# A change to a kernel

A Trainium2 kernel in raw Bass. Each change is traced through the code before it is run; then its result is given, and at the end why.

## The inputs

From the reference program:

~~~python
D_MODEL = 1024
BATCH = 1
SEQ = 256
DEPTH = 2
N_A_LAYERS = DEPTH // 2
N_B_LAYERS = DEPTH - N_A_LAYERS
PLE_DIM = 256
SSM_DIM = D_MODEL
SSM_GROUP_DIM = 16
SSM_GROUPS = SSM_DIM // SSM_GROUP_DIM
SSM_STATE = 64
SSM_CHUNK = 128
N_HEADS = 8
HEAD_DIM = 64
Q_BLOCK = 128
REL_BUCKETS = 32
REL_MAX_EXACT = REL_BUCKETS // 2
REL_MAX_DIST = 128
D_FF = 2816
CONV_WIDTH = 3
NEG_INF = -1e30
EPS = 1e-6
A_HEADS = 8
A_KV_HEADS = 2
A_WIDTH = A_HEADS * HEAD_DIM
A_KV_WIDTH = A_KV_HEADS * HEAD_DIM
IDX_HEADS = 4
IDX_DIM = 64
IDX_SCALE = (IDX_HEADS * IDX_DIM) ** -0.5
TOPK_MAX = 256
POOL_WINDOWS = (2, 4, 8, 16)
POOL_GROUP = 128
POOL_WIDTH = POOL_GROUP * len(POOL_WINDOWS)
EVEN_MIX_WIDTH = A_WIDTH + POOL_WIDTH
EVEN_IN_COLS = A_WIDTH + 2 * A_KV_WIDTH + IDX_HEADS * IDX_DIM + IDX_DIM + IDX_HEADS + POOL_WIDTH
C_HEADS = 16
C_WIDTH = C_HEADS * HEAD_DIM
D_FF_2 = -(-8 * D_MODEL // (3 * 256)) * 256
N_EVEN = (DEPTH + 1) // 2
N_ODD = DEPTH // 2
def setup_inputs(seed=0):
    out = dict(first_inputs(seed))
    for name, value in second_inputs(seed + 1).items():
        if name != "x":
            out[name + "_2"] = value
    return out
def setup_inputs(seed=0):
    import zlib
    import numpy as np
    out = dict(_drawn_inputs(seed))
    spreads = {}
    factors = {'ssm_norm': 3.835,
     'ssm_lambda_re': 8.0,
     'lambda_q1': 3.418,
     'lambda_k1': 4.62,
     'lambda_q2': 2.94,
     'lambda_k2': 4.326,
     'ple_norm': 3.691,
     'ev_q_norm_g_2': 8.0,
     'ev_k_norm_g_2': 8.0}
    for name, (base, spread) in spreads.items():
        noise = np.random.default_rng([zlib.crc32(name.encode()), seed]).standard_normal(out[name].shape)
        drawn = base * np.exp(spread * noise) if base else spread * noise
        out[name] = __import__('jax').numpy.asarray(drawn.astype(out[name].dtype))
    for name, factor in factors.items():
        out[name] = (out[name] * factor).astype(out[name].dtype)
    return out
~~~

## The kernel

This version passes the check below. Parts that the changes do not touch are left out, as marked.

~~~python
import math
from contextlib import ExitStack
import numpy as np
import concourse.bass as bass
from concourse import mybir
P = 128
D = 1024
T = 256
KT = D // P
TT = T // P
FF = 2816
STEPS = FF // (2 * P)
GROUPS, GDIM, STATE = 64, 16, 64
# ... lines 14 to 23 left out
RING = 6
SPLIT = 3
QUARTERS = 4
STAGES = [("w_in", 4), ("glu", 8), ("ffn0", 3 * STEPS), ("ple0", 5), ("kvq", 12), ("wo", 4),
          ("ffn1", 3 * STEPS), ("ple1", 5), ("evin", 7), ("evout", 4), ("ffn2", 3 * STEPS),
          ("qkv", 12), ("out", 4), ("ffn3", 3 * STEPS)]
START, BANK, N_SLOTS, _u = {}, {}, 0, 0
for _name, _n in STAGES:
# ... lines 32 to 41 stand in the diff
COLS, _c = {}, 0
for _name, _n in [("gain", len(GAINS) * KT), ("conv", 2 * 22 * 8), ("dskip", KT), ("qk", 2),
                  ("subln", 1), ("evqk", 2), ("lam", 4), ("pscale", 4), ("ones", P),
                  ("ident", P)]:
    COLS[_name] = (_c, _c + _n)
    _c += _n
N_COLS = _c
MIX = 15264
# ... lines 50 to 60 left out
class Count:
    def __init__(self, sem):
        self.sem, self.n, self.i, self.per = sem, 0, None, 0
# ... lines 64 to 67 left out
    def leave(self, turns):
        assert self.n - self.base == self.per, (self.n - self.base, self.per)
        self.n, self.i = self.base + self.per * turns, None
class Counts:
# ... lines 72 to 77 left out
    def up(self, ins, name):
        c = self.of(name)
        c.n += 1
        ins.then_inc(c.sem, 1)
# ... lines 82 to 84 left out
    def tell(self, name):
        c = self.of(name)
        c.n += 1
        self.eng.sem_inc(c.sem, 1)
    def wait(self, name, k=1):
        c = self.of(name)
        c.n += k
        self.eng.wait_ge(c.sem, c.value())
# ... lines 93 to 96 left out
    def leave(self, turns):
        for name in self.looped:
            self.of(name).leave(turns)
def program(nc, a, out):
# ... lines 101 to 103 left out
    with ctx:
        def sb(name, shape, dt=f32):
            return ctx.enter_context(nc.sbuf_tensor(name, shape, dt))
        ring = sb("ring", [P, RING, 2048])
        with nc.sbuf_tensor("s5_work", [P, 2, SPLIT, 2048], f32) as s5_work:
            pass
        w_hi = sb("w_hi", [P, SPLIT, 2048], f32r)
        w_lo = sb("w_lo", [P, SPLIT, 2048], f32r)
        x = sb("x", [P, KT, T])
        sq = sb("sq", [P, KT, T])
        par = sb("par", [P, N_COLS])
        rstd = sb("rstd", [P, T])
        tok = sb("tok", [P, 4])
        little = sb("little", [P, 8])
        with nc.sbuf_tensor("mix_r", [P, MIX], f32r) as mix_r:
            pass
# ... lines 120 to 126 stand in the diff
        aux = [side[:, i] for i in range(2)]
        eps, neg_lam, sub_g, lam_e = little[:, 0:1], little[:, 1:2], little[:, 2:3], little[:, 3:5]
        def pcol(name, lo=0, n=None):
            s, e = COLS[name]
            return par[:, s + lo:(s + lo + n) if n else e]
        ident, ones = pcol("ident"), pcol("ones")
        def gain(name, m):
            return pcol("gain", GAIN[name] * KT + m, 1)
        sems = {}
        def sem(name):
            if name not in sems:
                sems[name] = ctx.enter_context(nc.semaphore(name))
            return sems[name]
        ring_full = [sem(f"ring_full{i}") for i in range(RING)]
        DMAS = ["par", "x", "s5_par", "s5_mat", "s5_c", "s5_t", "pe0", "pe1", "bias_oh", "bias_w",
                "bias_r", "halves", "causal", "stickmask", "outd"]
        dma = {n: sem(f"dma_{n}") for n in DMAS}
        def carve(*sizes):
            at, views = 0, []
            for shape in sizes:
# ... lines 147 to 152 left out
                views.append(v)
# ... lines 154 to 166 left out
        s_craw, s_cn = halves(flat(s_cs)[:, 2048:4096]), halves(flat(s_sn)[:, 2048:3072], GDIM)
        s_t0, s_t1 = halves(flat(s_sn)[:, 3072:4096], GDIM), halves(ring[:, 0, 0:1024], GDIM)
        s_bt, s_bn = halves(ring[:, 5]), halves(ring[:, 0, 1024:2048], GDIM)
        s_ab = s_in[:, 0].rearrange("p k (a b) -> p k a b", b=32)
        def own(v, h):
            return v[STATE * h:STATE * h + STATE], slice(GDIM * h, GDIM * h + GDIM)
# ... lines 173 to 203 left out
        def hi(name):
            return opnd[SET[name]][:, 0]
        def lo(name):
            return opnd[SET[name]][:, 1]
        block = ctx.enter_context(nc.Block())
        @block.sync
        def _(sp):
            def load(r, slot):
                sp.dma_start(ring[:, r], a["stream"][slot].rearrange("a p n -> (a p) n")).then_inc(ring_full[r], 16)
# ... lines 213 to 219 left out
            def steady(first, turns):
                with sp.Fori(0, turns) as i:
                    for r in range(RING):
                        sp.wait_ge(sem("w_ready"), i * RING + (first - RING + r + 1))
                        load(r, bass.ds(i * RING + (first + r), 1))
            def listed(first, end):
                for s in range(first, end):
                    sp.wait_ge(sem("w_ready"), s - RING + 1)
                    load(s % RING, slice(streamed(s), streamed(s) + 1))
            first = START["qkv"] // RING * RING
            after = first + 3 * RING
            steady(RING, first // RING - 1)
            listed(first, after)
# ... lines 233 to 240 left out
        def _(pool):
            c = Counts(pool, sem)
            def low_part(s, k=0):
                c.wait("w_hi_ready")
                r, b = (s + k) % RING, (s + k) % SPLIT
                for q in range(QUARTERS):
                    cols = slice(q * 2048 // QUARTERS, (q + 1) * 2048 // QUARTERS)
                    ins = nc.gpsimd.tensor_tensor(w_lo[:, b, cols], ring[:, r, cols], w_hi[:, b, cols].bitcast(f32),
                                                  ALU.subtract)
                c.up(ins, "w_ready")
# ... lines 251 to 253 left out
            c.up(nc.gpsimd.memset(s_r[:, :, 0:1], 0.0), "s5_zero")
            for n in range(KT):
                z, m = s_z[:, n % 2], s_m[:, n % 2]
                c.wait("s5_prod", 2)
                if n:
                    c.wait("s5_p", 3)
# ... lines 260 to 266 stand in the diff
                turns = (end - first) // RING
                with pool.Fori(0, turns) as i:
                    c.enter(i, w_hi_ready=RING, w_ready=RING)
                    for k in range(RING):
                        low_part(first, k)
                    c.leave(turns)
                for s in range(first + turns * RING, end):
                    low_part(s)
            low_parts(START["glu"] + SPLIT, START["evout"] + SPLIT)
            c.wait("pool_in", 2)
            src, dst = e_u, e_pb
            for g in range(4):
                wdt = 2 ** g
                c.up_and_wait(nc.gpsimd.tensor_tensor(dst[:, g:, 16:], src[:, g:, 16:], src[:, g:, 16 - wdt:16 + T - wdt],
                                                      ALU.add), "pool_step")
                src, dst = dst, e_pa if g % 2 == 0 else e_pb
# ... lines 283 to 285 left out
                     "pool_step")
            pool.wait_ge(sem("pool_step"), c.of("pool_step").value())
            c.up(nc.gpsimd.tensor_tensor(e_cnt, e_cnt, e_u[:, :, 16:], ALU.subtract), "pooled")
            low_parts(START["evout"] + SPLIT, N_SLOTS)
        @block.scalar
# ... lines 291 to 301 stand in the diff
                while ahead[0] <= min(s, N_SLOTS - 1):
                    high_part(ahead[0])
                    ahead[0] += 1
            def new_operand(name, squares=True):
                for m in range(KT):
                    if squares:
                        c.up(A(sq[:, m], x[:, m], ACT.Square), "sq_ready")
                    c.up(A(hi(name)[:, m], x[:, m], ACT.Copy, scale=gain(name, m)), "hi_ready")
            def from_psum(name, m, src, buf, scale=1.0):
                b = buf[:, m % 2]
                if m >= 2:
                    act.wait_ge(sem("lo_ready"), KT * UNIT[name] + m - 1)
                c.up_and_wait(A(b, src, ACT.Copy, scale=scale), "act_step")
                c.up(A(hi(name)[:, m], b, ACT.Copy), "hi_ready")
            def rms(tokens=False):
                nc.scalar.preload_act_table_set("natural_log_exp_and_others")
                c.wait("ssq")
                c.up_and_wait(A(rstd[:], aux[1][:, 0:T], ACT.Ln, scale=1.0 / D, bias=eps), "act_step")
                c.up(A(rstd[:], rstd[:], ACT.Exp, scale=-0.5), "rstd")
                if tokens:
                    c.up_and_wait(A(tok[:, 2:4], aux[0][:, 0:2], ACT.Ln, scale=1.0 / D, bias=eps), "act_step")
                    c.up(A(tok[:, 2:4], tok[:, 2:4], ACT.Exp, scale=-0.5), "rstd_tok")
            act.dma_start(s_prep, a["s5_par"]).then_inc(dma["s5_par"], 16)
            act.dma_start(s_tmat, a["tmat"]).then_inc(dma["s5_t"], 16)
            act.wait_ge(dma["s5_par"], 16)
            w = s_small
            c.up(A(w[:, 0], s_prep[:, 2], ACT.Exp), "dt")
            c.wait("s5_mu")
            c.up(A(w[:, 8], w[:, 1], ACT.Exp), "mag")
            c.up(A(batch_order(w[:, 9]), pair_order(w[:, 1]), ACT.Exp, scale=2.0), "mag")
            c.wait("s5_turn")
            c.up(A(w[:, 6], w[:, 4], ACT.Sin, scale=TWO_PI), "s5_sc")
            c.up(A(w[:, 7], w[:, 4], ACT.Sin, scale=TWO_PI / 2), "s5_sc")
            act.wait_ge(dma["par"], 16)
            act.wait_ge(dma["x"], 16)
# ... lines 337 to 365 stand in the diff
                c.up_and_wait(A(s_cs[:, q], s_sn[:, q], ACT.Sin, scale=TWO_PI / 2), "s5_sin")
                c.up(A(s_sn[:, q], s_sn[:, q], ACT.Sin, scale=TWO_PI), "s5_sin")
                c.up_and_wait(A(s_cs[:, q], s_cs[:, q], ACT.Square), "s5_sin")
                c.up(A(s_cs[:, q], s_cs[:, q], ACT.Copy, scale=-2.0, bias=1.0), "s5_tables")
            def decay(n):
                if n:
                    c.wait("s5_scan", 2)
# ... lines 373 to 378 stand in the diff
                c.wait("s5_ab_ps")
                c.up(A(s_in[:, 0, r], acc[:, 2 * r:2 * r + 2].rearrange("p a b -> p (a b)"), ACT.Copy), "s5_ab_sb")
            c.wait("k0_ps")
            act.wait_ge(sem("s5_zero"), 2)
            for q in range(4):
                r = slice(32 * q, 32 * q + 32)
                c.up(A(s_k0[r, :, r], side[r, 0, 0:T].rearrange("p (m c) -> p m c", c=32), ACT.Copy), "k0_sb")
            s5_tables(2)
            s5_tables(3)
            def s5_act(m):
# ... lines 389 to 391 left out
                c.up(A(hi("s5")[:, m], b, ACT.Copy), "hi_ready")
# ... lines 393 to 398 left out
            high_parts_to(START["glu"] + 1)
            s5_act(KT - 2)
            s5_act(KT - 1)
            high_parts_to(START["glu"] + 2)
            def operand_tile(name, m):
                c.wait("x_ready")
                c.up(A(sq[:, m], x[:, m], ACT.Square), "sq_ready")
                c.up(A(hi(name)[:, m], x[:, m], ACT.Copy, scale=gain(name, m)), "hi_ready")
            for m in range(KT):
                s = START["glu"] + m
                high_parts_to(s + 2)
                act.wait_ge(sem("mm_done"), s + 1)
                c.up(A(f_gg[:, 0], up[m % 2][:, 1], ACT.Sigmoid), "gated")
                if m == KT - 1:
                    high_parts_to(s + 3)
                operand_tile("ffn0", m)
            def ffn(l, end):
                S = START[f"ffn{l}"]
                def tile(parity, part):
# ... lines 418 to 420 left out
                    c.up(A(opnd[1][:, 0, 2 * parity + part], h_ps, ACT.Copy), "h_hi")
                def slot(k, i=None):
                    if i is None:
                        high_parts_to(S + k + 3)
                    else:
                        high_part(S + k + 3, i)
                    j, part = (0, k) if k < 2 else ((k + 1) // 3, (k - 2) % 3)
                    if part != 2:
                        tile(j % 2, part)
                high_parts_to(S + 2)
                rms()
                for k in range(8):
                    slot(k)
                turns = 4 if end else 3
                with act.Fori(0, turns) as i:
                    c.enter(i, g_ready=4, gated=4, h_raw=4, h_hi=4, w_hi_ready=6)
                    for k in range(8, 14):
                        slot(k, i)
                    c.leave(turns)
                ahead[0] = S + 11 + 6 * turns
                for k in range(8 + 6 * turns, 32):
                    slot(k)
                if end:
                    high_parts_to(S + 34)
                    for m in range(KT):
                        operand_tile(end, m)
            def pe_operand(l):
                act.wait_ge(dma[f"pe{l}"], 16)
                for k in range(2):
                    c.up(A(opnd[1][:, 0, 6 + k], f_pe[:, k], ACT.Copy), "pe_hi")
            def ple(l, ends):
                S = START[f"ple{l}"]
                high_parts_to(S + 3)
                rms()
                for g in range(4):
# ... lines 456 to 458 left out
                    high_parts_to(S + g + 4)
                    for m in (2 * g, 2 * g + 1):
                        operand_tile(ends[0], m)
                for name in ends[1:]:
                    new_operand(name, squares=False)
            def residual(name, S):
                for m in range(KT):
                    high_parts_to(S + m // 2 + (3 if m >= 6 else 2))
                    operand_tile(name, m)
            def head_norms(n, count, raw, sqb, sq_r, first, banks):
                if n < count:
                    if n >= 2:
                        act.wait_ge(sem("qk_ready"), first + n - 1)
                    c.wait("hn_raw")
                    c.up_and_wait(A(sqb[:, n % 2], raw[:, n % 3], ACT.Square), "act_step")
                    if n:
                        act.wait_ge(sem("hn_ssq"), first + n)
                    c.up(A(sq_r[:, 0], sqb[:, n % 2], ACT.Copy), "hn_sq")
                if 1 <= n <= count:
# ... lines 478 to 480 left out
                    act.wait_ge(dve_read, first + n)
                    c.up_and_wait(A(b, banks[(n - 1) % 2], ACT.Ln, scale=1.0 / HD, bias=eps), "hn_ln")
                    c.up(A(b, b, ACT.Exp, scale=-0.5), "hn_rstd")
            def softmax_exp(n, lbuf, st):
# ... lines 485 to 487 left out
                for e in range(2):
                    L = lbuf[:, b].rearrange("p (c k) -> p c k", c=2)[:, e, 0:nk]
                    c.up(A(L, L, ACT.Exp, bias=st[:, 40 + 2 * b + e:41 + 2 * b + e],
                           accum_out=st[:, 44 + 2 * b + e:45 + 2 * b + e]), "exps")
            def attn_copy(n, at, per):
                nk = n % 2 + 1
                c.wait("at_ps")
                src = up[n % 2][:].rearrange("p a t -> p (a t)").rearrange("p (j k q) -> p j k q", j=per, k=4 // per)
                for j in range(per):
                    t = (n // 2) % 2
                    dst = at[:, per * t + j].rearrange("p (k q) -> p k q", k=2)[:, 0:nk, (n % 2) * P:(n % 2) * P + P]
                    c.up(A(dst, src[:, j, 0:nk], ACT.Copy), "at_sb")
            act.dma_start(f_pe[:, 0:2], a["p0"]).then_inc(dma["pe0"], 16)
            pe_operand(0)
            ffn(0, "ple0")
# ... lines 503 to 521 left out
            for n in range(2 * HEADS + 10):
# ... lines 523 to 527 left out
                if n % 2 and 9 <= n < 2 * HEADS + 9:
                    h = (n - 9) // 2
                    c.wait("o_ssq")
                    c.up_and_wait(A(d_q[:, h], aux[h % 2][:, T:2 * T], ACT.Ln, scale=1.0 / P, bias=eps), "o_ln")
# ... lines 532 to 539 left out
                if n == 0:
                    head_norms(8, 8, d_tmp, d_sq, d_sq_r, 0, [aux[0], aux[1]])
            residual("ffn1", START["wo"])
            act.dma_start(f_pe[:, 0:2], a["p1"]).then_inc(dma["pe1"], 16)
            pe_operand(1)
            ffn(1, "ple1")
            ple(1, ["even"])
            S = START["evin"]
            high_parts_to(S + 2)
# ... lines 549 to 553 left out
            rms(True)
            e_relu = e_at.rearrange("p a b -> p (a b)").rearrange("p (q h k) -> p q h k", q=2, h=4)
            for n in range(3 + 1):
                high_parts_to(S + (3, 5, 6, 8)[n])
                if n in (1, 2):
                    nk = P * n
                    c.wait("idx_ps")
                    c.up(A(e_relu[:, n - 1, :, 0:nk], acc[:, 0:4, 0:nk], ACT.Relu), "idx_relu")
                if n == 0:
                    act.wait_ge(dma["halves"], 32)
                    c.up(A(e_half_r, e_half, ACT.Copy), "half_r")
                head_norms(n, 3, e_tmp, e_sq, e_sq_r, 8, [aux[0], aux[1]])
            high_parts_to(S + 9)
            for n in range(8 + 5):
# ... lines 568 to 571 left out
                if n >= 6 and n % 2 == 0:
                    c.wait("pv")
                    h = n // 2 - 3
                    from_psum("mixed", h, aux[h % 2][:, 0:T], e_out)
            for m in range(4):
                c.wait("pool_ps")
                from_psum("mixed", 4 + m, acc[:, m, 0:T], e_out, pcol("pscale", m, 1))
            residual("ffn2", START["evout"])
            ffn(2, "odd")
            S = START["qkv"]
            high_parts_to(S + 2)
# ... lines 583 to 585 left out
            rms(True)
            for t in range(STICK_HALVES):
                if t % 2 == 0:
                    high_parts_to(S + min(t // 2, 12) + 2)
                p = stick_pair(t - 3)
                if p is not None:
# ... lines 592 to 594 left out
                    c.up(A(k_a[:, p % 2], k_z[:, p % 3], ACT.Exp), "a_sb")
                p = stick_pair(t - 1)
                if p is not None:
                    c.wait("z_abs")
                    b = k_t[:, p % 2]
                    c.up_and_wait(A(b, b, ACT.Exp, scale=-1.0), "act_step")
                    c.up(A(b, b, ACT.Ln, bias=1.0), "log1p")
                p = stick_pair(t - 4)
                if p is not None:
                    act.wait_ge(sem("stick_pv"), p + 1)
                    from_psum("stick", p, aux[p % 2][:, 0:T], k_out)
# ... lines 606 to 608 left out
        def _(dve):
# ... lines 610 to 613 left out
            def low_tile(name, m, squares=True):
                c.wait("hi_ready")
                c.up(V.scalar_tensor_tensor(lo(name)[:, m], x[:, m], gain(name, m), hi(name)[:, m].bitcast(f32),
                                            ALU.mult, ALU.subtract), "lo_ready")
                if squares:
                    add_square(m)
            def low_of(name, m, buf):
                c.wait("hi_ready")
                c.up(V.tensor_tensor(lo(name)[:, m], buf[:, m % 2], hi(name)[:, m].bitcast(f32), ALU.subtract),
                     "lo_ready")
# ... lines 624 to 632 left out
            c.up(V.memset(eps, EPS), "eps")
# ... lines 634 to 648 left out
            c.tell("s5_turn")
# ... lines 650 to 656 left out
            def w_low(s):
                c.wait("w_hi_ready")
                c.up(TTo(w_lo[:, s % SPLIT], ring[:, s % RING], w_hi[:, s % SPLIT].bitcast(f32), ALU.subtract), "w_ready")
            def evacuate(s):
                dve.wait_ge(sem("mm_done"), START["w_in"] + s + 1)
                dst = sq[:, 2 * s:2 * s + 2].rearrange("p a (s j) -> p a s j", s=2)
# ... lines 663 to 668 stand in the diff
                step(TTo(s_t1, src, g1, ALU.mult))
                for h in range(2):
                    t0, t1 = own(s_t0, h)[0], own(s_t1, h)[0]
                    (d0, cols), (d1, _) = own(dst0, h), own(dst1, h)
                    c.up(TTo(d0[:, :, cols], t0[:, 0], t1[:, 1], op0), name)
                    c.up(TTo(d1[:, :, cols], t1[:, 0], t0[:, 1], op1), name)
                dve.wait_ge(sem(name), c.of(name).value())
            def turns(g):
                q = slice(8 * g, 8 * g + 8)
                step(TTo(s_cs[:, q], s_tmat.unsqueeze(1).broadcast_to([P, 8, P]),
                         w[:, 5, q].unsqueeze(2).broadcast_to([P, 8, P]), ALU.mult))
# ... lines 680 to 689 stand in the diff
            also(V.tensor_scalar(w[:, 16], w[:, 16], -2.0, 1.0, ALU.mult, ALU.add))
            step(TTo(w[:, 11], w[:, 6], w[:, 8], ALU.mult))
            also(TTo(w[:, 10], w[:, 16], w[:, 8], ALU.mult))
            step(TTo(w[:, 19], w[:, 11], li, ALU.mult))
            also(STT(w[:, 18], w[:, 10], -1.0, lr, ALU.add, ALU.mult))
            step(TTo(w[:, 2], w[:, 11], lr, ALU.mult))
# ... lines 696 to 700 left out
            step(TTo(w[:, 13], w[:, 2], w[:, 17], ALU.mult))
            also(TTo(w[:, 2], w[:, 12], w[:, 11], ALU.mult))
            also(TTo(w[:, 19], w[:, 13], w[:, 11], ALU.mult))
            step(TTo(w[:, 3], w[:, 13], w[:, 10], ALU.mult))
            also(TTo(w[:, 14], w[:, 18], w[:, 19], ALU.subtract))
            step(TTo(w[:, 15], w[:, 2], w[:, 3], ALU.add))
# ... lines 707 to 717 stand in the diff
            c.wait("lam_exp")
            step(TTo(neg_lam, little[:, 4:5], little[:, 3:4], ALU.subtract))
# ... lines 720 to 726 stand in the diff
            complex_product(s5_cm[:, 0, 1], s5_cm[:, 1, 1], s_cn, 14, 15, ALU.subtract, ALU.add, "s5_cm")
            evacuate(2)
            turns(2)
            turns(3)
            w_low(START["glu"])
            evacuate(3)
            def both(table, n):
                return table[:, 4 * n:4 * n + 4].unsqueeze(1).broadcast_to([P, 2, 4, P])
            def s5_products(n):
# ... lines 736 to 741 left out
                bu = acc[:, 2 * b:2 * b + 2].rearrange("p e (i k t) -> p k (e i) t", i=2, k=2)
# ... lines 743 to 757 left out
                z, sn = s_z[:, b], s_sn[:, 4 * n:4 * n + 4]
                c.up(TTo(s_pc[:, b], both(s_cs, n), z, ALU.mult), "s5_p")
                c.up(STT(s_ps[:, b, 0], z[:, 0], -1.0, sn, ALU.mult, ALU.mult), "s5_p")
                c.up(TTo(s_ps[:, b, 1], z[:, 1], sn, ALU.mult), "s5_p")
            def y_bank(m):
                return up[m % 2][:, 0] if m % 4 < 2 else side[:, m % 2, 0:T]
            def s5_output(m):
                dve.wait_ge(sem("s5_y"), 2 * (m // 2) + 2)
                if m >= 2:
                    dve.wait_ge(sem("lo_ready"), KT + m - 1)
                c.up(STT(by_parity(s_y[:, m % 2]), sq[:, m].rearrange("p (s j) -> p s j", s=2), pcol("dskip", m, 1),
                         y_bank(m).rearrange("p (s j) -> p s j", s=2), ALU.mult, ALU.add), "s5_ysum")
            def s5_low(m):
                c.wait("hi_ready")
                c.up(TTo(lo("s5")[:, m], s_y[:, m % 2], hi("s5")[:, m].bitcast(f32), ALU.subtract), "lo_ready")
            dve.wait_ge(sem("s5_zero"), 2)
            s5_products(0)
            for n in range(KT):
                if n + 1 < KT:
# ... lines 777 to 785 left out
            w_low(START["glu"] + 1)
# ... lines 787 to 790 left out
            for m in range(KT):
                c.wait("gated")
                step(V.tensor_tensor(f_h[:, 0], up[m % 2][:, 0], f_gg[:, 0], ALU.mult))
                c.tell("up_free")
                c.up_and_wait(V.tensor_tensor(x[:, m], x[:, m], f_h[:, 0], ALU.add), "x_ready")
                if m:
                    low_tile("ffn0", m - 1)
            low_tile("ffn0", KT - 1)
            def ffn(l, end):
# ... lines 800 to 805 left out
                def tile(s, k, u, i, n, parity, part):
                    dve.wait_ge(sem("mm_done"), s + k + 1 if i is None else i * 6 + (s + k + 1))
# ... lines 808 to 824 left out
                    else:
                        over_rms(side[:, :, 0:T], u)
                        c.tell("g_ready")
                    c.wait("gated")
                    c.up_and_wait(V.tensor_tensor(h_ps, f_gg[:, 0], val_ps, ALU.mult), "h_raw")
                    hh, hl = opnd[1][:, 0, 2 * parity + part], opnd[1][:, 1, 2 * parity + part]
# ... lines 831 to 833 left out
                for j in range(3):
                    for part in range(2):
                        s = S + part if j == 0 else S + 3 * j - 1 + part
                        tile(s, 0, (up0 + part) % 2, None, 2 * j + part, j % 2, part)
                with dve.Fori(0, 4) as i:
                    c.enter(i, **(dict(dve_step=20, up_free=4, g_ready=4, gated=4, h_raw=4, h_hi=4, h_ready=4) if conv
                                  else dict(up_free=4, g_ready=4, gated=4, h_raw=4, h_hi=4, h_ready=4)))
                    for j in (3, 4):
                        for part in range(2):
                            tile(S + 8, 3 * (j - 3) + part, (up0 + part) % 2, i, 2 * j + part, j % 2, part)
                    c.leave(4)
                for m in range(KT):
                    if m % 2 == 0:
                        c.wait("acc_bank") if m < KT - 2 else dve.wait_ge(sem("mm_done"), S + 33)
                    c.up_and_wait(V.tensor_tensor(x[:, m], x[:, m], acc[:, m // 2, (m % 2) * T:(m % 2) * T + T],
                                                  ALU.add), "x_ready")
                    if m and end:
                        low_tile(end, m - 1)
                if end:
                    low_tile(end, KT - 1)
            def pe_operand():
                for k in range(2):
                    c.wait("pe_hi")
                    c.up(V.tensor_tensor(opnd[1][:, 1, 6 + k], f_pe[:, k], opnd[1][:, 0, 6 + k].bitcast(f32),
                                         ALU.subtract), "pe_ready")
            def ple(l, ends):
# ... lines 860 to 862 left out
                for g in range(4):
                    b = 2 * (g % 2)
                    dve.wait_ge(sem("mm_done"), S + g + 2)
                    over_rms(f_u[:, b:b + 2, 2:258], (u0 + g) % 2)
                    c.tell("ple_u")
                    c.wait("gated")
                    step(V.tensor_tensor(f_c[:, b:b + 2], f_c[:, b:b + 2],
                                         acc[:, g].rearrange("p (a t) -> p a t", a=2), ALU.mult))
                    for e in range(2):
                        m = 2 * g + e
                        c.up_and_wait(V.tensor_tensor(x[:, m], x[:, m], f_c[:, b + e], ALU.add), "x_ready")
                        if m:
                            low_tile(ends[0], m - 1)
                low_tile(ends[0], KT - 1)
                c.tell("mix_free")
                for name in ends[1:]:
                    for m in range(KT):
                        low_tile(name, m, squares=False)
            def residual(name, S, u0):
                for g in range(4):
                    dve.wait_ge(sem("mm_done"), S + g + 1)
                    for e in range(2):
                        m = 2 * g + e
                        c.up_and_wait(V.tensor_tensor(x[:, m], x[:, m], up[(u0 + g) % 2][:, e], ALU.add), "x_ready")
                        if m:
                            low_tile(name, m - 1)
                    c.tell("up_free")
                low_tile(name, KT - 1)
            def values(s, u, dst, n):
                dve.wait_ge(sem("mm_done"), s + 1)
                for t in range(TT):
                    step(V.tensor_scalar(dst[:, t], up[u][:, t, 0:n], tok[:, 2 + t:3 + t], None, ALU.mult))
            def head_raw(n, s, u, tmp):
                dve.wait_ge(sem("mm_done"), s + 1)
# ... lines 897 to 955 left out
            for n in range(2 * HEADS + 10):
# ... lines 957 to 969 left out
                if n % 2 and n >= 11:
                    h = (n - 11) // 2
                    dve.wait_ge(sem("o_norm"), h + 1)
                    c.wait("hi_ready")
                    c.up(V.scalar_tensor_tensor(lo("diff")[:, h], sq[:, h], sub_g, hi("diff")[:, h].bitcast(f32),
                                                ALU.mult, ALU.subtract), "lo_ready")
# ... lines 976 to 982 left out
            dve.wait_ge(sem("mm_done"), S + 1)
# ... lines 984 to 989 left out
            def even_normed(n):
                c.wait("hn_rstd")
                src = e_tmp[:, n % 3].rearrange("p (a t) -> p a t", a=2)
                bc = e_sq[:, n % 2].rearrange("p (a t) -> p a t", a=2)
                if n == 0:
                    c.up_and_wait(V.scalar_tensor_tensor(e_k, src[:, 0], pcol("evqk", 0, 1), bc[:, 0],
                                                         ALU.mult, ALU.mult), "qk_ready")
                else:
                    c.up_and_wait(V.scalar_tensor_tensor(e_q[:, 2 * n - 2:2 * n], src, pcol("evqk", 1, 1), bc,
                                                         ALU.mult, ALU.mult), "qk_ready")
            def pooled_slot(g):
                dve.wait_ge(sem("mm_done"), S + 6 + g)
# ... lines 1002 to 1029 left out
            dve.wait_ge(sem("mm_done"), S + 3)
# ... lines 1031 to 1054 left out
            def stick_projection(i):
                kind, g, u = STICK_ORDER[i][0], int(STICK_ORDER[i][1]), (u0 + i) % 2
                if kind == "v":
                    values(S + i, u, k_v[:, :, g * 256:(g + 1) * 256], 256)
                    c.tell("up_free")
                else:
                    dve.wait_ge(sem("mm_done"), S + i + 1)
                    over_rms((k_k if kind == "k" else k_q)[:, 2 * g:2 * g + 2], u)
                c.tell("stick_qkv")
            dve.wait_ge(dma["stickmask"], 32)
            mask = k_mask.unsqueeze(1).broadcast_to([P, 2, 384])
            for t in range(STICK_HALVES):
# ... lines 1067 to 1074 left out
                if p is not None:
                    c.wait("remain")
                    z = heads(k_z[:, p % 3])
                    c.up(V.tensor_tensor(z, z, acc[:, 2:4, 0:384], ALU.subtract), "log_a")
                p = stick_pair(t - 1)
                if p is not None:
# ... lines 1081 to 1083 left out
                    c.up_and_wait(V.scalar_tensor_tensor(heads(k_z[:, p % 3]), acc[:, 0:2, 0:384], HD ** -0.5, mask,
# ... lines 1085 to 1095 left out
        def _(pe):
            c = Counts(pe, sem)
            MM = nc.tensor.matmul
            used = [0]
            def slot_ready(s, i=None):
                pe.wait_ge(sem("w_ready"), s + 1 if i is None else i * 6 + (s + 1))
            def bank(i=None, loop_uses=0):
                u = used[0]
                used[0] += 1
                if u >= 2:
                    pe.wait_ge(sem("up_free"), u - 1 if i is None else i * 4 + (u - 1))
                return up[u % 2]
            def three(o, l_hi, l_lo, r_hi, r_lo, start, stop):
                MM(o, l_hi, r_hi, start=start, stop=False, skip_group_check=True)
                MM(o, l_lo, r_hi, start=False, stop=False, skip_group_check=True)
                return MM(o, l_hi, r_lo, start=False, stop=stop, skip_group_check=True)
            def up_slot(name, s, i=None, fresh=False, tiles=2):
                slot_ready(s, i)
                o = bank(i)
                b = s % SPLIT
                for k in range(KT):
                    if fresh:
                        c.wait("hi_ready")
                        c.wait("lo_ready")
                    for m in range(tiles):
                        w = slice((2 * k + m) * P, (2 * k + m + 1) * P)
                        ins = three(o[:, m], w_hi[:, b, w], w_lo[:, b, w], hi(name)[:, k], lo(name)[:, k],
                                    k == 0 and m == 0, k == KT - 1)
                c.up(ins, "mm_done")
            def begin_slot(s):
                slot_ready(s)
                return bank()
            def slot_part(name, s, o, ks, fresh=True):
                b = s % SPLIT
                for k in ks:
                    if fresh:
                        c.wait("hi_ready")
                        c.wait("lo_ready")
                    for m in range(2):
                        w = slice((2 * k + m) * P, (2 * k + m + 1) * P)
                        ins = three(o[:, m], w_hi[:, b, w], w_lo[:, b, w], hi(name)[:, k], lo(name)[:, k],
                                    k == 0 and m == 0, k == KT - 1)
                if ks[-1] == KT - 1:
                    c.up(ins, "mm_done")
            def token_slot(name, s, fresh=False):
                slot_ready(s)
                o = bank()
                b = s % SPLIT
                for k in range(KT):
                    if fresh:
                        c.wait("hi_ready")
                        c.wait("lo_ready")
                    for t in range(TT):
                        w = slice(2 * k * P, (2 * k + 2) * P)
                        q = slice(t * P, (t + 1) * P)
                        ins = three(o[:, t], hi(name)[:, k, q], lo(name)[:, k, q], w_hi[:, b, w], w_lo[:, b, w],
                                    k == 0 and t == 0, k == KT - 1)
                c.up(ins, "mm_done")
            def down_slot(s, ops, first, last, i=None, each=False, added=None):
                slot_ready(s, i)
                b = s % SPLIT
                for m in range(KT):
                    if added is not None and m % 2 == 0:
                        pe.wait_ge(sem("x_ready"), added + m + 2)
                    for k in range(2):
                        w = slice((8 * k + m) * P, (8 * k + m + 1) * P)
                        ins = three(acc[:, m // 2, (m % 2) * T:(m % 2) * T + T], w_hi[:, b, w], w_lo[:, b, w],
                                    opnd[1][:, 0, ops + k], opnd[1][:, 1, ops + k],
                                    first and k == 0 and m % 2 == 0, last and k == 1)
# ... lines 1165 to 1167 left out
            def rms(tokens=False, adds=KT - 1):
                c.wait("sq_sum", adds)
                ins = MM(aux[1][:, 0:T], ones, sq[:, 0], start=True, stop=True)
                if tokens:
                    for t in range(TT):
                        ins = MM(aux[0][:, t:t + 1], sq[:, 0, t * P:(t + 1) * P], ones[:, 0:1], start=True, stop=True)
                c.up(ins, "ssq")
            pe.wait_ge(dma["par"], 16)
# ... lines 1176 to 1182 stand in the diff
                    o = acc[:, 2 * r + m // 4, (m % 4) * P:(m % 4) * P + P]
                    ins = nc.tensor.transpose(o, s_in[:, 1, r, m * P:(m + 1) * P], ident)
# ... lines 1185 to 1193 stand in the diff
                for m in range(KT):
# ... lines 1195 to 1200 stand in the diff
                    for q in range(4):
                        ins = MM(side[32 * q:32 * q + 32, 0, 32 * m:32 * m + 32], s_bt[:, r, 4 * m + q],
                                 s5_cm[:, r, 0, 4 * m + q], start=(r == 0), stop=(r == 1),
                                 tile_position=(0, 32 * q), skip_group_check=True)
            c.up(ins, "k0_ps")
            def s5_in(n):
# ... lines 1207 to 1211 left out
                for s in range(2):
                    for i in range(2):
                        for r in range(2):
                            for e in range(2):
# ... lines 1216 to 1218 left out
                                ins = MM(acc[:, q, at:at + P], s_in[rows, s, r, m * P:(m + 1) * P],
                                         sq[rows, m, s * P:(s + 1) * P], start=(s == 0 and i == 0 and r == 0),
                                         stop=(s == 1), skip_group_check=True)
                c.up(ins, "s5_bu")
            def s5_out(n):
                M, b = n // 2, n % 2
                def bank(i):
                    return up[i][:, 0] if M % 2 == 0 else side[:, i, 0:T]
                if b == 0:
                    if M >= 2:
                        c.wait("s5_ysum", 2)
                    for i in range(2):
                        MM(bank(i)[:, 0:P], s_k0[:, 2 * M + i], sq[:, 2 * M + i, 0:P], start=True, stop=False,
                           skip_group_check=True)
                c.wait("s5_p", 3)
                for i in range(2):
                    for k, v in enumerate((s_pc[:, n % 2, 0], s_pc[:, n % 2, 1], s_ps[:, n % 2, 1],
                                           s_ps[:, n % 2, 0])):
                        for odd in range(2):
                            for e in range(2):
                                q = 2 * b + e
                                pair, cols = 4 * (2 * M + i) + q, slice(32 * q, 32 * q + 32)
                                o = bank(i)[cols, P:T] if odd else bank(i)[cols, 1:P]
                                rhs = v[:, 2 * e + i] if odd else v[:, 2 * e + i, 0:P - 1]
                                ins = MM(o, s5_cm[:, k % 2, 1 - odd, pair], rhs, start=False, stop=(k == 3),
                                         tile_position=(0, 32 * q), skip_group_check=True)
# ... lines 1245 to 1250 left out
            for n in range(KT):
# ... lines 1252 to 1255 left out
                if n == KT - 1:
                    c.wait("s5_ysum", 2)
                    o = begin_slot(START["glu"])
                    slot_part("s5", START["glu"], o, range(4))
                s5_out(n)
            S = START["glu"]
            slot_part("s5", S, o, range(4, KT))
            for m in range(1, KT):
                up_slot("s5", S + m)
            def ffn(l, name):
                S = START[f"ffn{l}"]
                assert used[0] == BANK[f"ffn{l}"]
                up_slot(name, S, fresh=True)
                rms()
                up_slot(name, S + 1)
                up_slot(name, S + 2)
                up_slot(name, S + 3)
                def down(s, parity, first=False, last=False, i=None, each=False):
                    c.wait("h_ready", 2)
                    ins = down_slot(s, 2 * parity, first, last, i, each)
                    c.up(ins, "mm_done")
                down(S + 4, 0, first=True)
                up_slot(name, S + 5)
                up_slot(name, S + 6)
                down(S + 7, 1)
                with pe.Fori(0, 4) as i:
                    c.enter(i, h_ready=4, mm_done=6)
                    for k in (0, 3):
                        up_slot(name, S + 8 + k, i)
                        up_slot(name, S + 9 + k, i)
# ... lines 1286 to 1289 left out
            def ple(l):
# ... lines 1291 to 1294 left out
                c.up(ins, "mm_done")
                for g in range(4):
                    up_slot(f"ple{l}", S + g + 1, fresh=(g == 0))
                    if g == 0:
                        rms()
            def head_stats(n, sq_r, half_r, banks):
# ... lines 1301 to 1304 left out
                MM(banks[n % 2], half_r, sq_r[:, 0], start=True, stop=False, skip_group_check=True)
                c.up(MM(banks[n % 2], half_r, sq_r[:, 1], start=False, stop=True, skip_group_check=True), "hn_ssq")
# ... lines 1307 to 1317 left out
            def head_values(h, o, v, at, rows):
                MM(o[:, 0:T], v[:, 0], at[:, 0:T], start=True, stop=False, skip_group_check=True)
                return MM(o[:, P:T], v[:, 1], at[:, T + P:2 * T], start=False, stop=True, skip_group_check=True)
            ffn(0, "ffn0")
# ... lines 1322 to 1332 left out
            c.wait("hi_ready", 8)
            c.wait("lo_ready", 8)
# ... lines 1335 to 1425 left out
            for n in range(8 + 4):
# ... lines 1427 to 1434 left out
                if n >= 5 and n % 2:
                    h = (n - 5) // 2
                    pe.wait_ge(sem("at_sb"), at0 + 4 * (h + 1))
                    if h >= 2:
                        pe.wait_ge(sem("hi_ready"), KT * UNIT["mixed"] + h - 1)
# ... lines 1440 to 1459 left out
            def stick_half(i, half, o):
                b, token = (S + i) % SPLIT, STICK_ORDER[i][0] == "v"
                for k in range(4 * half, 4 * half + 4):
                    if i == 0:
                        c.wait("hi_ready")
                        c.wait("lo_ready")
                    for m in range(2):
                        first, last = k == 0 and m == 0, k == KT - 1
# ... lines 1468 to 1498 left out
            def stick_values(p):
                c.wait("a_sb")
                pe.wait_ge(sem("stick_qkv"), 1 + STICK_ORDER.index(f"v{p // 2}"))
                if p >= 2:
                    pe.wait_ge(sem("hi_ready"), KT * UNIT["stick"] + p - 1)
# ... lines 1504 to 1556 left out
def _stream(i):
    s = [_up(c) for c in _pieces(i["ssm_w_in"][0])]
    glu = i["ssm_w_glu"][0]
# ... lines 1560 to 1568 left out
    kv, wq = i["kv_w"], i["attn_w_q"][0]
# ... lines 1570 to 1657 left out
~~~

## The check

Each version is built for the chip and then run in the instruction-level simulator with its race detector on. The run must end, and the outputs must be finite and agree with the reference within bounds. A version can fail by a data race, a semaphore race, a deadlock, NaN or inf, wrong values, a read of memory that it has not written, or a refusal by the build. The simulator fills memory that was never written with NaN and refuses most reads of bytes that still belong to an earlier tile.

## Change 1, to the kernel above

~~~diff
--- before.py
+++ after.py
@@ -32,10 +32,10 @@
     START[_name], BANK[_name] = N_SLOTS, _u
     N_SLOTS += _n
     _u += {"ffn": 2 * STEPS, "ple": 4}.get(_name[:3], _n)
-UNITS = ["ssm", "s5", "ffn0", "ple0", "kv", "q", "diff", "ffn1", "ple1", "even", "mixed", "ffn2",
+UNITS = ["s5", "ffn0", "ple0", "kv", "q", "diff", "ffn1", "ple1", "even", "mixed", "ffn2",
          "odd", "stick", "ffn3"]
 UNIT = {n: i for i, n in enumerate(UNITS)}
-SET = dict(ssm=1, s5=1, ffn0=0, ple0=0, kv=1, q=0, diff=1, ffn1=0, ple1=0, even=1, mixed=1,
+SET = dict(s5=1, ffn0=0, ple0=0, kv=1, q=0, diff=1, ffn1=0, ple1=0, even=1, mixed=1,
            ffn2=0, odd=0, stick=1, ffn3=0)
 GAINS = ["ssm", "ffn0", "ple0", "kv", "q", "ffn1", "ple1", "even", "ffn2", "odd", "ffn3"]
 GAIN = {n: i for i, n in enumerate(GAINS)}
@@ -120,7 +120,10 @@
         mix = sb("mix", [P, MIX])
         with nc.sbuf_tensor("s5_cm", [P, 2, 2, PAIRS, 32], f32) as s5_cm:
             pass
-        opnd = [sb(f"opnd{i}", [P, 2, KT, T], f32r) for i in range(2)]
+        opnd = [sb("opnd0", [P, 2, KT, T], f32r)]
+        with nc.sbuf_tensor("ssm_x", [P, KT, T], f32) as ssm_x:
+            pass
+        opnd.append(sb("opnd1", [P, 2, KT, T], f32r))
         acc = ctx.enter_context(nc.psum_tensor("acc", [P, 4, 512], f32))
         up = [ctx.enter_context(nc.psum_tensor(f"up{i}", [P, 2, T], f32)) for i in range(2)]
         side = ctx.enter_context(nc.psum_tensor("side", [P, 2, 512], f32))
@@ -260,7 +263,7 @@
                 c.up(nc.gpsimd.tensor_tensor(z[:, 0], z[:, 0], m[:, 1], ALU.add), "s5_sum")
                 c.up(nc.gpsimd.tensor_tensor(z[:, 1], m[:, 0], z[:, 1], ALU.subtract), "s5_sum")
             first = START["glu"] + 2
-            c.wait("w_hi_ready", first)
+            c.wait("w_hi_ready", first - START["glu"])
             c.wait("w_ready", first)
             low_part(first)
             def low_parts(first, end):
@@ -291,11 +294,11 @@
         def _(act):
             c = Counts(act, sem)
             A = nc.scalar.activation
-            ahead = [0]
+            ahead = [START["glu"]]
             def high_part(s, i=None):
                 dyn = 0 if i is None else i
                 act.wait_ge(ring_full[s % RING], dyn * 16 + 16 * (s // RING + 1))
-                if s >= SPLIT:
+                if s >= START["glu"] + SPLIT:
                     act.wait_ge(sem("mm_done"), dyn * RING + (s - SPLIT + 1))
                 c.up(A(w_hi[:, s % SPLIT], ring[:, s % RING], ACT.Copy), "w_hi_ready")
             def high_parts_to(s):
@@ -337,29 +340,9 @@
             act.dma_start(s_in[:, 1], a["s5_b"].rearrange("p r m t -> p r (m t)")).then_inc(dma["s5_mat"], 16)
             act.dma_start(s_craw, a["s5_c"]).then_inc(dma["s5_c"], 16)
             for m in range(KT):
-                c.up(A(hi("ssm")[:, m], x[:, m], ACT.Copy, scale=gain("ssm", m)), "hi_ready")
-            high_parts_to(0)
+                c.up(A(ssm_x[:, m], x[:, m], ACT.Copy, scale=gain("ssm", m)), "ssm_ready")
             for m in range(KT):
                 c.up(A(sq[:, m], x[:, m], ACT.Square), "sq_ready")
-            high_parts_to(2)
-            for r in range(2):
-                c.wait("s5_bt_ps")
-                src = acc[:, 2 * r:2 * r + 2].rearrange("p a (b c) -> p (a b) c", c=32)
-                if r == 0:
-                    act.wait_ge(sem("w_ready"), 1)
-                for h in range(2):
-                    part, cols = own(src, h)
-                    c.up(A(own(s_bn, h)[0][:, r], part[:, :, cols], ACT.Copy, scale=1.0 - 2.0 * r), "s5_bn")
-                c.up(A(s_bt[:, r], src, ACT.Copy, scale=1.0 - 2.0 * r), "s5_bt")
-            c.wait("lam_sum")
-            c.up(A(lam_e, aux[1][:, 0:2], ACT.Exp), "lam_exp")
-            c.wait("eps")
-            rms()
-            high_parts_to(3)
-            act.wait_ge(dma["s5_c"], 16)
-            for h in range(2):
-                part, cols = own(s_craw, h)
-                c.up(A(own(s_cn, h)[0], part[:, :, :, cols], ACT.Copy), "s5_cn")
             def s5_tables(g):
                 q = slice(8 * g, 8 * g + 8)
                 c.wait("s5_frac")
@@ -373,6 +356,22 @@
                 src = w[:, 9, 4 * n:4 * n + 4].unsqueeze(2).broadcast_to([P, 4, P - 1])
                 c.up(A(s_r[:, :, 1:P], src, ACT.Copy), "s5_r")
             s5_tables(0)
+            c.wait("s5_bt_ps", 2)
+            b_ps = [acc[:, 2 * r:2 * r + 2].rearrange("p a (b c) -> p (a b) c", c=32) for r in range(2)]
+            for r in range(2):
+                for h in range(2):
+                    part, cols = own(b_ps[r], h)
+                    c.up(A(own(s_bn, h)[0][:, r], part[:, :, cols], ACT.Copy, scale=1.0 - 2.0 * r), "s5_bn")
+            c.wait("lam_sum")
+            c.up(A(lam_e, aux[1][:, 0:2], ACT.Exp), "lam_exp")
+            c.wait("eps")
+            rms()
+            for r in range(2):
+                c.up(A(s_bt[:, r], b_ps[r], ACT.Copy, scale=1.0 - 2.0 * r), "s5_bt")
+            act.wait_ge(dma["s5_c"], 16)
+            for h in range(2):
+                part, cols = own(s_craw, h)
+                c.up(A(own(s_cn, h)[0], part[:, :, :, cols], ACT.Copy), "s5_cn")
             s5_tables(1)
             high_parts_to(START["glu"])
             for r in range(2):
@@ -663,6 +662,7 @@
                 src = up[s % 2][:].rearrange("p a (j s) -> p a s j", s=2)
                 r = by_parity(rstd[:]).unsqueeze(1).broadcast_to([P, 2, 2, P])
                 c.up_and_wait(TTo(dst, src, r, ALU.mult), "up_free")
+                c.tell("w_ready")
             def complex_product(dst0, dst1, src, f0, f1, op0, op1, name):
                 g0, g1 = (w[:, f].unsqueeze(1).unsqueeze(3).broadcast_to([P, 2, PAIRS, GDIM]) for f in (f0, f1))
                 also(TTo(s_t0, src, g0, ALU.mult))
@@ -680,10 +680,9 @@
                 step(V.tensor_scalar(s_sn[:, q], s_cs[:, q], ROUND, -ROUND, ALU.add, ALU.add))
                 step(TTo(s_sn[:, q], s_cs[:, q], s_sn[:, q], ALU.subtract))
                 c.tell("s5_frac")
-            dve.wait_ge(dma["x"], 16)
-            for m in range(KT):
-                low_tile("ssm", m, squares=False)
-            w_low(0)
+            dve.wait_ge(dma["s5_t"], 16)
+            turns(0)
+            turns(1)
             c.wait("mag", 2)
             c.wait("s5_sc", 2)
             step(TTo(w[:, 16], w[:, 7], w[:, 7], ALU.mult))
@@ -707,11 +706,6 @@
             c.wait("sq_ready", KT)
             for h in (4, 2, 1):
                 c.up_and_wait(TTo(sq[:, 0:h], sq[:, 0:h], sq[:, h:2 * h], ALU.add), "sq_sum")
-            w_low(1)
-            w_low(2)
-            dve.wait_ge(dma["s5_t"], 16)
-            turns(0)
-            turns(1)
             c.wait("s5_clear", 2)
             c.wait("s5_bn", 4)
             complex_product(s_ab[:, 0], s_ab[:, 1], s_bn, 10, 11, ALU.add, ALU.subtract, "s5_ab")
@@ -720,7 +714,6 @@
             step(V.tensor_scalar(neg_lam, neg_lam, -LAM_INIT, None, ALU.add))
             c.wait("rstd")
             evacuate(0)
-            w_low(3)
             c.wait("s5_cn", 2)
             complex_product(s5_cm[:, 0, 0], s5_cm[:, 1, 0], s_cn, 12, 13, ALU.subtract, ALU.add, "s5_cm")
             evacuate(1)
@@ -1176,7 +1169,17 @@
             c.wait("lam_prod")
             c.up(MM(aux[1][:, 0:2], ones, tok[:, 0:2], start=True, stop=True), "lam_sum")
             S = START["w_in"]
-            up_slot("ssm", S, fresh=True)
+            def whole_slot(s, fresh=False):
+                pe.wait_ge(ring_full[s], 16)
+                o = bank()
+                for k in range(KT):
+                    if fresh:
+                        c.wait("ssm_ready")
+                    for m in range(2):
+                        ins = MM(o[:, m], ring[:, s, (2 * k + m) * P:(2 * k + m + 1) * P], ssm_x[:, k],
+                                 start=(k == 0 and m == 0), stop=(k == KT - 1), skip_group_check=True)
+                c.up(ins, "mm_done")
+            whole_slot(S, fresh=True)
             pe.wait_ge(dma["s5_mat"], 16)
             for r in range(2):
                 for m in range(KT):
@@ -1185,9 +1188,8 @@
                 c.up(ins, "s5_bt_ps")
             c.wait("lam_exp")
             rms(adds=3)
-            up_slot("ssm", S + 1)
-            up_slot("ssm", S + 2)
-            up_slot("ssm", S + 3)
+            whole_slot(S + 1)
+            whole_slot(S + 2)
             c.wait("s5_ab", 4)
             c.wait("s5_bt", 2)
             for r in range(2):
@@ -1195,6 +1197,7 @@
                     o = acc[:, 2 * r + m // 4, (m % 4) * P:(m % 4) * P + P]
                     ins = nc.tensor.transpose(o, s_ab[:, r, 4 * m:4 * m + 4].rearrange("p a b -> p (a b)"), ident)
                 c.up(ins, "s5_ab_ps")
+            whole_slot(S + 3)
             c.wait("s5_cm", 4)
             for m in range(KT):
                 for r in range(2):
~~~

### Trace

1. Hunks in diff order.
- UNITS and SET lose "ssm", so every later UNIT index falls by one.
- opnd is built in two parts; a float32 `ssm_x` [P, KT, T] is opened and closed just before `opnd1`, so its bytes lie under opnd1.
- Pool: the first `w_hi_ready` wait becomes first - START["glu"].
- ACT: `ahead` starts at START["glu"]; `high_part` waits for `mm_done` only from START["glu"] + SPLIT.
- ACT prologue: writes `ssm_x` with `ssm_ready` in place of hi("ssm") with `hi_ready`; the block of s5_bn, s5_bt, lam_exp, rms and s5_cn moves behind `s5_tables(0)`, and its wait on `w_ready` is dropped.
- DVE: `evacuate` gains `c.tell("w_ready")`; the eight `low_tile("ssm", ...)` calls and `w_low(0..3)` go; `turns(0)`, `turns(1)` move up.
- PE: `whole_slot` replaces `up_slot("ssm", ...)`, with one fp32 matmul per tile from `ring`; slot 3 moves behind the s5_ab transposes.

2. Stage numbers. w_in has 4 slots, so START["w_in"] = 0 and START["glu"] = 4; glu takes slots 4 to 11. RING = 6, SPLIT = 3, KT = 8.

3. UNIT. Before, ssm = 0 and s5 = 1; now s5 = 0, ffn0 = 1, and so on. Absolute waits written as `KT * UNIT[name] + ...` (from_psum, the PE waits on `hi_ready` for "mixed" and "stick") drop by 8. The producers drop by 8 as well: `hi_ready` loses the eight increments of hi("ssm"), `lo_ready` loses the eight of `low_tile("ssm", m, squares=False)`. Those forms stay consistent. Question: is any absolute wait on these two semaphores written with a literal instead of UNIT? Step 9 takes that up.

4. `w_ready` and Pool. Previously w_low(0..3) gave 4, then w_low(4) and w_low(5) made 6. Now evacuate(0..3) gives 4 through `c.tell("w_ready")`, and the same w_low(START["glu"]) and w_low(START["glu"] + 1) make 6. Pool waits for first = 6 of `w_ready`, then low_part(6) adds the seventh. `w_hi_ready` now counts only slots from 4, so slots 4 and 5 give 2 = 6 - 4, and low_part(6) waits for 3. DVE's w_low(4) waits for 1 and w_low(5) for 2. The counts agree.

5. `high_part`. Slots 4, 5, 6 fill w_hi banks 1, 2, 0 for the first time, so no earlier matmul reads them as `w_hi`; slot 7 waits `mm_done` >= 5, which is slot 4's matmul, and slots 4 and 7 share bank 1. The counting closes. Whether s5_work, which lies under w_hi and w_lo, is used beyond this point depends on the carving lines, which are left out; the printed lines leave that open.

6. `whole_slot`. Slot 0: `pe.wait_ge(ring_full[0], 16)`, `bank()` u = 0, eight `ssm_ready` waits against eight ACT increments. Operands are float32 SBUF tiles, output [P, T] in up[0], and start is set only on k = 0, m = 0. The Trainium skill's PSUM page says that a first_mm clears the written bits over the whole 2 KiB bank for the quadrants written, and that a matmul without it overwrites where the bit is clear. The m = 1 half of the bank therefore overwrites at k = 0 and accumulates afterwards, which is right. Slot 2 waits `up_free` >= 1 and slot 3 >= 2, given by evacuate(0) and evacuate(1).

7. ring[0] reuse. s_bn and s_t1 are views of ring[:, 0]. ACT now writes s_bn after `c.wait("s5_bt_ps", 2)`. PE raises that count on transposes issued after slot 0's matmuls, and the TensorE page states that matmuls complete in program order, so the reads of ring[0] are finished. DVE writes s_t1 only after `c.wait("s5_bn", 4)`. This replaces the dropped `w_ready` wait. The reload of ring[0] by sync waits for `w_ready` >= 1, but sync's early loads are left out, so what else holds it cannot be seen.

8. Prologue order across engines. ACT's `s5_tables(0)` waits `s5_frac`, which DVE tells in `turns(0)`, before DVE waits on `mag`, `s5_sc` or `s5_bn`; ACT has already issued mag and s5_sc. PE waits `lam_exp`, which ACT gives after s5_bn and lam_sum. ACT's rms waits `ssq`, which needs three `sq_sum`, made by DVE before its s5_bn wait. evacuate(0) needs rstd and slot 0. whole_slot(2) needs evacuate(0), which comes after DVE's s5_ab; the PE s5_ab transposes follow slot 2. whole_slot(3) needs evacuate(1), which needs s5_cn from ACT. ACT reaches s5_cn without needing the later PE work. No cycle appears in the printed prologue.

9. Back to the question of step 3. In DVE's `s5_output(m)`, printed and touched by no hunk:
`if m >= 2: dve.wait_ge(sem("lo_ready"), KT + m - 1)`.
It guards the double buffer `s_y[:, m % 2]`: s5_low(m - 2) must have read it. Before, lo_ready was 8 from ssm plus m - 1 from s5, so KT + m - 1 was exact, with KT standing for KT * UNIT["s5"] = 8. Now UNIT["s5"] = 0, and s5_low(0) to s5_low(m - 2) give only m - 1.

10. By hand. m = 0 and m = 1 skip the wait. m = 2 requires lo_ready >= 9. The printed incrementers of lo_ready are low_tile, low_of and s5_low, all on DVE. Before s5_output(2), the low_tile("ssm") calls are gone; s5_low can have run for tiles 0 and 1 only, because s5_low(2) needs s_y of tile 2, which s5_output(2) writes. lo_ready is at most 2. low_tile("ffn0", 0) comes later in the same DVE queue. At m = 7 the demand would be 14 against at most 7.

11. Could the call be absent? The loop body between `if n + 1 < KT:` and `w_low(START["glu"] + 1)` is left out. PE's `s5_out` waits `s5_ysum` by 2 at M = 2 and again at M = 3, and by 2 more at n = KT - 1, so at least tile 2's s5_ysum is required for PE to proceed. s5_ysum's printed source is s5_output. ACT's `s5_act` covers tiles up to KT - 1 as well. So m = 2 is reached, whichever order the omitted lines use.

12. Consequence. DVE stops at a wait on a semaphore only DVE itself raises later. PE then stops at `s5_ysum`, ACT stops for tiles that never come, and sync and Pool follow. Nothing times out of it or clears it.

13. Weighing. The counts on w_ready, w_hi_ready, ssm_ready and up_free agree; the omitted carving and early loads leave a possible race unproved. The stale literal `KT + m - 1` blocks on every schedule, at s5_output(2). The forecast is a hang in the S5 stage.

Verdict before the run: it deadlocks (chance of passing: 3 in 100).

### Result

The version deadlocked.

~~~text
DeadlockException: Deadlock detected!
simulate(): machine quiescent with 51 timeline(s) still parked — deadlock:
  core 0 I-12618: parked on SemWait { wait: SyncWait { sync_type: semaphore, id: 123, ant_name: Some("w_ready"), wait_mode: sem_ge_reg, wait_value: None, wait_reg: Some("SP_tmp_72") }, receive_overhead_ns: 0 }
  core 0 I-2318: parked on SemWait { wait: SyncWait { sync_type: semaphore, id: 192, ant_name: Some("lo_ready"), wait_mode: sem_ge_imm, wait_value: Some(9), wait_reg: None }, receive_overhead_ns: 7 }
  core 0 I-289: parked on SemWait { wait: SyncWait { sync_type: semaphore, id: 127, ant_name: Some("s5_prod"), wait_mode: sem_ge_imm, wait_value: Some(14), wait_reg: None }, receive_overhead_ns: 8 }
  core 0 I-5587: parked on SemWait { wait: SyncWait { sync_type: semaphore, id: 129, ant_name: Some("s5_p"), wait_mode: sem_ge_imm, wait_value: Some(18), wait_reg: None }, receive_overhead_ns: 29 }
[cut]
~~~

## Trying a fix

Steps 9 and 10 found it: the message's lo_ready wait for 9 is s5_output(2). The base must be KT * UNIT["s5"]. Likewise, w_low(START["glu"]) now gives w_ready its fourth count before evacuate(3), so sync may load slot 9 over ring[3] before whole_slot(3) reads it; swap them.

~~~diff
--- before.py
+++ after.py
@@ -722,6 +722,6 @@
             turns(2)
             turns(3)
+            evacuate(3)
             w_low(START["glu"])
-            evacuate(3)
             def both(table, n):
                 return table[:, 4 * n:4 * n + 4].unsqueeze(1).broadcast_to([P, 2, 4, P])
@@ -758,5 +758,5 @@
                 dve.wait_ge(sem("s5_y"), 2 * (m // 2) + 2)
                 if m >= 2:
-                    dve.wait_ge(sem("lo_ready"), KT + m - 1)
+                    dve.wait_ge(sem("lo_ready"), KT * UNIT["s5"] + m - 1)
                 c.up(STT(by_parity(s_y[:, m % 2]), sq[:, m].rearrange("p (s j) -> p s j", s=2), pcol("dskip", m, 1),
                          y_bank(m).rearrange("p (s j) -> p s j", s=2), ALU.mult, ALU.add), "s5_ysum")
~~~

With UNIT["s5"] at 0, s5_output(2) needs one lo_ready increment and s5_output(7) needs six, all given by earlier s5_low calls. The swap makes w_ready 1 to 4 mean that slots 0 to 3 were read, with 5 and 6 from w_low; PE needs no w_low before whole_slot(3), so it adds no cycle. The left-out early loads and carving could still hide a race over ring[0] or s5_work, so a pass is likely but not certain. Chance of passing: 78 in 100.

The patched version passed the check.

The run confirms that the base `KT * UNIT["s5"]` ends the deadlock; the patched version was not run on a chip. The swap was not tested alone. Its race is a guess at sync's left-out early loads: `s_bt` lies in `ring[:, 5]` and feeds the k0 matmuls behind `whole_slot(3)`, so slot 5's load, and slot 9's after it, likely wait already. The swap then only adds order and gives up `w_low(START["glu"])` running before `evacuate(3)`.

## Why change 1 failed

The deciding rule, that a wait must not need increments that only follow it in the same queue, comes from the code. Before the change the eight `low_tile("ssm", m, squares=False)` increments supplied the 8 that `KT` stood for. With the mended base the wait again guards the double buffer `s_y[:, m % 2]`. A chip would hang too: the Trainium skill's page on hangs lists unsatisfiable semaphore waits as a cause (not run).

The trace in hindsight. The forecast of the trace was right, and steps 9 and 10 decided it.

Step 13's "on every schedule" holds, since DVE's queue order fixes it. Step 10's list of printed `lo_ready` incrementers misses the one on `lo("diff")` in DVE's attention loop. It is in DVE's queue too, after the blocked wait, so the bound of 2 stands. Step 12 is likely wrong on where PE stops: the printed part of the message has no wait on `s5_ysum`, and its `s5_p` wait for 18 fits PE in `s5_out(5)`, since Pool waits for `s5_prod` 14 before its own `s5_p` 18.

Step 11 reasoned around the left-out loop body through the printed `s5_ysum` waits. Steps 5 and 7 left the carving of s5_work and sync's early loads open; the pass of the patched version shows no fault there in the simulator only. The trace named no second fault, and the run does not show that the one the try added was real.

To carry over. When a change removes an entry from a table that numbers semaphore units, and the increments that went with it, search every absolute wait on those semaphores for a literal that stands for the old index, here `KT` for `KT * UNIT["s5"]`.
